# A change to a kernel

A Trainium2 kernel in raw Bass. Each change is traced through the code before it is run; then its result is given, and at the end why.

## The inputs

From the reference program:

~~~python
D_MODEL = 1024
BATCH = 1
SEQ = 1024
DEPTH = 1
N_HEADS = 8
HEAD_DIM = 64
ATT_WIDTH = N_HEADS * HEAD_DIM
PATTERNS = ((128, 1), (512, 4), (2048, 16))
SSM_GROUPS = 16
SSM_GROUP_CH = 16
SSM_WIDTH = SSM_GROUPS * SSM_GROUP_CH
SSM_STATE = 64
D_FF = 2048
CONV_W = 3
IN_WIDTH = 3 * ATT_WIDTH + SSM_WIDTH + 2 * D_MODEL
EPS = 1e-6
NEG_INF = -1e30
CHUNK = 128
A_GROUPS = 8
A_WIDTH = 512
A_HEAD = A_WIDTH // A_GROUPS
B_WIDTH = 512
CONV_WIDTH = 3
C_WIDTH = 512
POOL_WINDOWS = (2, 4, 8, 16)
C_GROUP = C_WIDTH // len(POOL_WINDOWS)
IN_TOTAL = 3 * A_WIDTH + 4 * B_WIDTH + 2 * C_WIDTH + 3 * D_MODEL
RMS_EPS = 1e-6
LN_EPS = 1e-5
_first_inputs = second_inputs
_narrow_inputs = second_inputs
_drawn_inputs = setup_inputs
def setup_inputs(seed=0):
    out = dict(first_inputs(seed))
    for name, value in second_inputs(seed + 1).items():
        if name != "x":
            out[name + "_2"] = value
    return out
def setup_inputs(seed=0):
    import zlib
    import numpy as np
    out = dict(_drawn_inputs(seed))
    spreads = {}
    factors = {'g_mix': 8.0,
     'b_gate': 8.0,
     'a_re': 64.0,
     'a_im': 46.8,
     'log_dt': 55.544,
     'b_re': 64.0,
     'b_im': 57.88,
     'c_re': 64.0,
     'c_im': 58.752,
     'b_glu': 8.0,
     'g_ffn': 5.034,
     'b_conv': 7.328}
    for name, (base, spread) in spreads.items():
        noise = np.random.default_rng([zlib.crc32(name.encode()), seed]).standard_normal(out[name].shape)
        drawn = base * np.exp(spread * noise) if base else spread * noise
        out[name] = __import__('jax').numpy.asarray(drawn.astype(out[name].dtype))
    for name, factor in factors.items():
        out[name] = (out[name] * factor).astype(out[name].dtype)
    return out
~~~

## The kernel

This version passes the check below. Parts that the changes do not touch are left out, as marked.

~~~python
from contextlib import ExitStack, contextmanager
import numpy as np
import concourse.bass as bass
from concourse import mybir
ACT = mybir.ActivationFunctionType
ALU = mybir.AluOpType
F32 = mybir.dt.float32
F32R = mybir.dt.float32r
P = 128
T = 1024
D = 1024
KD = D // P
HALF = 512
NB = 256
HEADS, HD = 8, 64
# ... lines 16 to 21 left out
CHUNK = 8
NCH = T // CHUNK
LOGC = 3
FF = 2048
CONV = 3
W2 = 512
K2 = W2 // P
# ... lines 29 to 33 left out
MASKED = -1e30
N_US, N_QKV, N_GATE, N_PROJ, N_OUT, N_FFN = 0, 1, 7, 15, 19, 23
N_V2, N_S, N_P, N_WO, N_END = 55, 57, 85, 97, 101
# ... lines 37 to 42 stand in the diff
UNITS = ([(kind, 0, p) for p in range(1, 8) for kind in ("fa", "fv")]
         + [("gate", g, j) for g in range(2) for j in range(4)]
         + [("xc", 0, 0), ("zc", 0, 0), ("gate", 2, 0), ("xc", 0, 1), ("gate", 2, 1), ("zc", 0, 1), ("gate", 2, 2)]
# ... lines 46 to 49 left out
UNIT_OF = {u: n for n, u in enumerate(UNITS)}
# ... lines 51 to 59 left out
PREP_STEPS = 24
S5_DVE = dict(zeros_ready=1, krylov_ready=2, ct_ready=4, read_out_ready=5, bu_read=6, x_ready=8, y_read=9, y_gated=11, y_low=13)
S5_ACT = dict(dt_ready=1, turn_ready=3, drive_ready=4, taps_ready=6, yc_ready=7, y_active=9, sig_ready=11, y_high=13)
def unit_of(i):
    return N_F + i if i < NF else N_S + i - NF
def blocks_before(n):
    return min(max(n - N_F, 0), NF) + min(max(n - N_S, 0), NS - NF)
def units_before(n):
# ... lines 68 to 74 stand in the diff
    return sum(KIND[i] == "gate" for i in range(n % 2, n + 1, 2))
ROWS_A = dict(b_ada=48, g_mix=8, b_gate=16, g_ffn=8, b_conv=16, c=8, a_re=8, a_im=8, d_skip=2, b_glu=2,
# ... lines 77 to 79 left out
    at, out = 0, {}
# ... lines 81 to 84 left out
AHEAD = 3
# ... lines 86 to 122 left out
def build(nc, a, out):
    ctx = ExitStack()
    with ctx:
        base = -(-nc.sbuf_base // 512) * 512
        kib = 1024
        def at(name, shape, offset, dt=F32):
            return nc.alloc_sbuf_tensor_at(name, shape, dt, offset=base + offset)
        fence = ctx.enter_context(nc.sbuf_tensor("fence", [P, (nc.sbuf_top - base) // 4], F32))
        act_h = at("act_h", [P, KD, T], 0, F32R)
        act_l = at("act_l", [P, KD, T], 32 * kib, F32R)
        w_h = at("w_h", [P, 2, KD, NB], 64 * kib, F32R)
        w_l = at("w_l", [P, 2, KD, NB], 80 * kib, F32R)
        in2_h = at("in2_h", [P, 4, T], 96 * kib, F32R)
        in2_l = at("in2_l", [P, 4, T], 112 * kib, F32R)
        raw = at("raw", [P, 2, KD, NB], 128 * kib)
# ... lines 138 to 148 left out
        mod = keep("mod", [P, 48])
# ... lines 150 to 153 left out
        late = spot[0]
# ... lines 155 to 181 left out
        h_t = at("h_t", [P, KD, T], 160 * kib)
# ... lines 183 to 241 left out
        two, three = 159 * kib, 191 * kib
        assert spot[0] <= two, spot[0] / kib
        vg = at("vg", [P, QB, W2], three)
        merged = at("merged", [P, KD, T], two)
        w7_h = at("w7_h", [P, NPRE, KD // 2, P], 64 * kib, F32R)
        w7_l = at("w7_l", [P, NPRE, KD // 2, P], 80 * kib, F32R)
        sums_s = at("sum1", [P, KD // 2, P], 78 * kib), at("sum2", [P, KD // 2, P], 94 * kib)
        sums_f = at("sum1_f", [P, KD // 2, P], late), at("sum2_f", [P, KD // 2, P], late + 2 * kib)
        tsum = [at("tb12", [P, KD // 2, 4, HALF], 96 * kib, F32R), at("tb34", [P, KD // 2, 4, HALF], two, F32R)]
        tsum_f = [at("tb12_f", [P, KD // 2, 4, HALF], 96 * kib), at("tb34_f", [P, KD // 2, 4, HALF], two)]
        quads = at("quads", [P, 2, KD, T], 0)
# ... lines 253 to 258 stand in the diff
        o_sq = at("o_sq", [P, LAST_C * P], 96 * kib)
        o_ssq = at("o_ssq", [P, 5, QB], 104 * kib)
        tiles = [(h, qb) for h in range(HEADS) for qb in range(QB - 1, -1, -1)]
        NT = len(tiles)
        NH = QB
        STAGED = 5
# ... lines 265 to 278 left out
        ps = ctx.enter_context(nc.psum_tensor("ps", [P, 4, T], F32))
# ... lines 280 to 285 left out
        f_d = nc.dram_tensor("f_scratch", [2, 2 * KD, P, T], F32).ap()
# ... lines 287 to 306 left out
        def pair(name, n=2):
            return [ctx.enter_context(nc.semaphore(f"{name}{i}")) for i in range(n)]
        ada_in, w_in_, ws_in = pair("ada_in"), pair("w_in"), pair("ws_in")
# ... lines 310 to 312 left out
        x_in, dt_in = pair("x_in", QB // 2), ctx.enter_context(nc.semaphore("dt_in"))
        ada0_in, x2_out = pair("ada0_in", len(ADA_PARTS)), pair("x2_out")
        c_in = ctx.enter_context(nc.semaphore("c_in"))
        f_out, h2_out = (s["s5_in"], 16 * 7), (s["s5_store"], 16 * (3 + 2 * CHUNK))
        f_in = (s["u_in"], 16 * CHUNK), (s["s5_load"], 16 * (CHUNK + 2))
        h2_back = (s["y_in"], 16 + 64), (s["y_spill"], 64), (s["vec_in"], 32)
        hs_in, sg_in, op_in, g2_out, sig_in = x_in[0:3], x_in[3], ada0_in[4], ada0_in[0:2], ada0_in[2:4]
# ... lines 320 to 322 left out
        def later(count):
            return 32 + count
        def beyond(sem, count):
# ... lines 326 to 333 stand in the diff
        def col_a(name, j=0, n=1):
            return cols_a[:, at_a[name] + j:at_a[name] + j + n]
        def col_b(name, j=0, n=1):
            return cols_b[:, at_b[name] + j:at_b[name] + j + n]
        def weights(name, col, n=NB, row=0, k=KD):
            w = a[name][0]
            return w[row:row + k * P, :].rearrange("(k p) n -> p k n", p=P)[:, :, col]
        def raw_of(n):
            return raw[:, 0 if N_GATE + 1 < n < N_PROJ + 2 else n % 2]
        def slot(i):
            return ps[:, i, :]
# ... lines 345 to 348 left out
        def bank_of(n, name):
            i = 4 * (n % 2) + "abed".index(name)
# ... lines 351 to 356 stand in the diff
            return h_streams[b][:]
        def first_of(c):
            return tsum_f[0][:, c // 2, 2 * (c % 2), :]
        def second_of(c):
            return tsum_f[0][:, c // 2, 2 * (c % 2) + 1, :]
        def quarter_of(i):
            return i // 2, slice(HALF * (i % 2), HALF * (i % 2) + HALF)
# ... lines 364 to 399 left out
        def _(sp):
# ... lines 401 to 410 left out
            def first(k, col):
                sp.dma_start(raw[:, k, :, :], weights("w_in", bass.ds(col, NB))).then_inc(w_in_[k], 16)
            def first_chunks(lo, hi, done):
                sp.dma_start(raw[:, 0, lo:hi, :],
                             weights("w_in", bass.ds(3 * ATT, NB), row=lo * P, k=hi - lo)).then_inc(done, 16)
# ... lines 416 to 422 left out
            sp.dma_start(h_d[KD - 2:KD].rearrange("c p t -> p c t"), h_t[:, KD - 2:KD, :]).then_inc(h_top_out[0], 16)
            first(1, 0)
            for m, name in enumerate(("b_re", "b_im")):
                sp.dma_start(b_in[:, m], a[name][0].rearrange("(t g) n c -> (g n) t c", g=2)).then_inc(s["s5_in"], 16)
            for m, name in enumerate(("c_re", "c_im")):
# ... lines 428 to 430 left out
            sp.dma_start(w_glu[:], a["w_glu"][0].rearrange("(k p) n -> p k n", p=P)).then_inc(s["s5_in"], 16)
            sp.dma_start(h_d[0:KD - 2].rearrange("c p t -> p c t"), h_t[:, 0:KD - 2, :]).then_inc(s["h_out"], 16)
# ... lines 433 to 439 stand in the diff
                else:
                    sp.wait_ge(s["w_split"], splits_before(n - 1))
                sp.sem_inc(s["passed"], 1)
                sp.dma_start(raw_of(n)[:, 0:kc, :],
                             weights(name, bass.ds(col, NB), row=row, k=kc)).then_inc(w_in_[k], 16)
# ... lines 445 to 489 left out
            def head(h):
                e, row = h % 2, slice(HD * (h % 2), HD * (h % 2) + HD)
# ... lines 492 to 608 left out
            def load_down(j):
                n, q = N_D + j, j // 4
                load(n, n % 2, "w_down", j % 4 * NB, row=q * W2, kc=K2)
# ... lines 612 to 616 left out
            def f_back(q, hl, dst, tok=slice(0, T)):
                sp.dma_start(dst.bitcast(F32), f_d[hl, 4 * q:4 * q + 4, :, tok].rearrange("c p t -> p c t"))\
                  .then_inc(f_in[q % 2][0], 16)
            for j in range(4):
                load_up(j)
            for n in range(NF):
# ... lines 623 to 626 left out
                if n == NF - 1:
                    sp.wait_ge(*beyond(f_out, 32 * (KD - 1)))
                    for th in range(2):
                        sp.wait_ge(s["prod_done"], NPRE * n + 1 + th)
# ... lines 631 to 633 left out
                elif KIND[n] == "fa":
                    f_store(UNITS[n][2] - 1)
            sp.wait_ge(s["prod_done"], NPRE * (NF - 1) + 5)
            sp.wait_ge(*beyond(h2_out, 32))
            def h_back2(i, c):
                sp.dma_start(h_t[:, c, :], h2_d[c].rearrange("c p t -> p c t")).then_inc(h2_back[i][0], 16)
            for i in range(2):
                h_back2(i, slice(2 * i, 2 * i + 2))
            load_down(2)
# ... lines 643 to 650 stand in the diff
                load_down(j)
# ... lines 652 to 664 stand in the diff
            for h in range(2):
                for c in range(K2):
# ... lines 667 to 788 left out
        def _(pool):
# ... lines 790 to 818 left out
                pool_step = Steps(pool, s["staged"])
# ... lines 820 to 853 left out
            stage_step = Steps(pool, s["staged"])
# ... lines 855 to 891 left out
            def unit_weights(i):
                n = unit_of(i)
                w = raw[:, n % 2]
                w11, w12, w21, w22 = (w[:, k:KD:2, P * h:P * h + P] for h in range(2) for k in range(2))
                sum1, sum2 = sums_f if i < NF else sums_s
                pool.wait_ge(w_in_[n % 2], 16 * (n // 2 + 1))
                if i:
                    pool.wait_ge(s["w7_done"], NPRE * i)
                    pool.wait_ge(s["sum_done"], 4 * i)
                if i == NF:
                    pool.wait_ge(s["gemm"], units_before(N_V2) + 3)
                nc.gpsimd.tensor_tensor(sum1[:], w21, w22, ALU.add).then_inc(s["sum_done"], 1)
                pool.wait_ge(s["sum_done"], 4 * i + 1)
                nc.gpsimd.tensor_tensor(sum2[:], sum1[:], w11, ALU.subtract).then_inc(s["sum_done"], 1)
                nc.gpsimd.tensor_tensor(w21, w11, w21, ALU.subtract).then_inc(s["sum_done"], 1)
                pool.wait_ge(s["sum_done"], 4 * i + 3)
                for o, x in enumerate((sum2[:], w11, sum1[:], w22, w21, w12, w12)):
                    if o == 6:
                        pool.wait_ge(s["w7_done"], NPRE * i + 6)
                        nc.gpsimd.tensor_tensor(w12, w12, sum2[:], ALU.subtract).then_inc(s["sum_done"], 1)
                        pool.wait_ge(s["sum_done"], 4 * i + 4)
                    pool.wait_ge(s["w7_high"], NPRE * i + o + 1)
                    nc.gpsimd.tensor_tensor(w7_l[:, SLOTS[o]], x, w7_h[:, SLOTS[o]].bitcast(F32), ALU.subtract)\
                      .then_inc(s["w7_done"], 1)
            def single_behind(n, m, i, kc):
                pool.wait_ge(s["prod_done"], NPRE * (i - 1) + (5 if m else 2))
# ... lines 918 to 926 stand in the diff
                late_half_first(n)
            for i in range(NF, NS):
# ... lines 929 to 952 left out
        def _(pe):
# ... lines 954 to 970 left out
            def product_pair(slots, k, kc, high, low, ready, base=0, split=None, head=None, within={}):
                for c in range(kc):
# ... lines 973 to 985 left out
                    for i in range(4):
# ... lines 987 to 992 left out
                        for p, (w, x) in enumerate(((w_h, high), (w_h, low), (w_l, high))):
                            last = nc.tensor.matmul(slot(slots[cg])[:, tok], w[:, k, c, P * cg:P * cg + P], x[:, c, tok],
                                                    start=(c == 0 and p == 0), stop=(c == kc - 1 and p == 2),
                                                    skip_group_check=True)
                        if c == kc - 1 and i % 2:
                            last.then_inc(s["gemm"], 1)
            def rows_chunk(dst, k, t0, t, c):
                tok = slice((t0 + t) * P, (t0 + t + 1) * P)
                for p, (w, x) in enumerate(((w_h, act_h), (w_h, act_l), (w_l, act_h))):
                    last = nc.tensor.matmul(dst[:, NB * t:NB * t + NB], x[:, c, tok], w[:, k, c, :],
                                            start=(c == 0 and p == 0), stop=(c == KD - 1 and p == 2),
                                            skip_group_check=True)
# ... lines 1005 to 1010 left out
            def split_done(n):
                pe.wait_ge(s["w_split"], splits_before(n) + 1)
# ... lines 1013 to 1224 left out
            def values(u):
# ... lines 1226 to 1240 left out
                for j in range(2):
                    first, second = 4 * u + 2 * j, 4 * u + 2 * j + 1
# ... lines 1243 to 1294 left out
            for cg in range(2):
                product(slot(2 + cg), 0, cg, KD, act_h, act_l).then_inc(s["gemm"], 1)
            for th in range(2):
                for u in range(4):
                    if th == 0:
                        split_done(N_OUT + 2 + u // 2)
# ... lines 1301 to 1306 left out
                    product_half(slot(u), 1 - u // 2, u % 2, KD, act_h, act_l, th, after=after)\
                        .then_inc(s["gemm"] if th else s["first_half"], 1)
            def seventh(n, o, bank, high, low, first, ready=None):
# ... lines 1310 to 1316 stand in the diff
                                                skip_group_check=True)
                last.then_inc(s["prod_done"], 1)
            def quarter_tokens(x, odd, th):
                return lambda c: x[:, 2 * c + odd, HALF * th:HALF * th + HALF]
            def sums(i, hl):
                return lambda c: tsum[i // 2][:, c, 2 * (i % 2) + hl, :]
# ... lines 1323 to 1328 left out
            def unit(n, early=0):
                fresh = n in (0, NF)
# ... lines 1331 to 1390 left out
            product_half(slot(0), 1, 0, KD, act_h, act_l, 1, each=s["u_ready"], base=U_FFN + KD).then_inc(s["gemm"], 1)
            product_half(slot(1), 1, 1, KD, act_h, act_l, 1).then_inc(s["gemm"], 1)
            product_half(slot(2), 0, 0, KD, act_h, act_l, 1).then_inc(s["gemm"], 1)
            product(slot(3), 0, 1, KD, act_h, act_l).then_inc(s["gemm"], 1)
            for n in range(NF):
                unit(n)
            def down_half(dst, q, cg, k, th, rest=None, after={}):
                tok = slice(HALF * th, HALF * th + HALF)
                for c in range(K2):
                    if rest is not None and c == K2 // 2:
                        split_done(rest)
                    high, low = down_operand(q, c, tok)
                    for p, (w, x) in enumerate(((w_h, high), (w_h, low), (w_l, high))):
                        last = nc.tensor.matmul(dst[:, tok], w[:, k, c, P * cg:P * cg + P], x,
                                                start=(c == 0 and p == 0), stop=(c == K2 - 1 and p == 2))
# ... lines 1406 to 1418 stand in the diff
                    else:
                        pe.wait_ge(s["down_read"], AHEAD + 8 * q + u - 3)
# ... lines 1421 to 1426 stand in the diff
                for u in range(4, KD):
                    n = N_D + 12 + u // 2
                    after = {}
                    if th == 0:
                        if u == 4:
                            pe.wait_ge(s["down_read"], AHEAD + 8 * 3 + 1)
# ... lines 1433 to 1442 left out
            def rows_of(h, b, t):
                bank = V2_BANKS[h][t]
                return ps[:, bank // 2, HALF * (bank % 2) + NB * b:HALF * (bank % 2) + NB * b + NB]
            def rows_tile(h, b, t, c):
                tok = slice((4 * h + t) * P, (4 * h + t + 1) * P)
                for p, (w, x) in enumerate(((w_h, act_h), (w_h, act_l), (w_l, act_h))):
                    last = nc.tensor.matmul(rows_of(h, b, t), x[:, c, tok], w[:, 1 - b, c, :],
                                            start=(c == 0 and p == 0), stop=(c == KD - 1 and p == 2),
                                            skip_group_check=True)
# ... lines 1452 to 1494 left out
            def branch_product(m, cg):
                dst = slot(2 * (m % 2) + cg)
                for th in range(2):
                    for c in range(K2):
                        high, low = operand(m // 4, c, th)
# ... lines 1500 to 1565 left out
        def _(act):
# ... lines 1567 to 1771 left out
            def weights_high(i, o):
                n = unit_of(i)
                w = raw[:, n % 2]
                w11, w12, w21, w22 = (w[:, k:KD:2, P * h:P * h + P] for h in range(2) for k in range(2))
                sum1, sum2 = sums_f if i < NF else sums_s
                src, need = ((sum2[:], 2), (w11, 0), (sum1[:], 2), (w22, 0), (w21, 3), (w12, 0), (w12, 4))[o]
                act.wait_ge(w_in_[n % 2], 16 * (n // 2 + 1))
                if need:
                    act.wait_ge(s["sum_done"], 4 * i + need)
                if i == 0:
                    act.wait_ge(s["gemm"], units_before(N_FFN) + (2 if o < 3 else 4))
                elif i == NF:
                    act.wait_ge(s["gemm"], units_before(N_V2) + (3 if o < 3 else 4))
                else:
                    act.wait_ge(s["prod_done"], NPRE * (i - 1) + o + 1)
                A.activation(w7_h[:, SLOTS[o]], src, ACT.Copy).then_inc(s["w7_high"], 1)
            def part(n, i, func, sem, dst=None):
                if i == 0:
                    act.wait_ge(s["prod_done"], NPRE * n + 6)
                    act.wait_ge(s["r_done"], n + 1)
                    A.activation(dst if dst is not None else quad(n, 0), bank_of(n, "a"), func).then_inc(s["c11_act"], 1)
                    act.wait_ge(s["c11_act"], n + 1 - units_of(TIMES_FIRST, n))
                    return
                act.wait_ge(s["c_done"], 3 * n + {3: 1, 2: 2, 1: 3}[i])
# ... lines 1796 to 1802 stand in the diff
                if o == 0:
                    act.wait_ge(s["prod_done"], NPRE * n + 2)
                    if n not in (0, 1, NF, NF + 1):
                        act.wait_ge(*released(n - 2))
                    A.activation(quad(n, 0), bank_of(n, "a"), ACT.Copy).then_inc(s["p_copied"], 1)
                else:
                    act.wait_ge(s["prod_done"], NPRE * n + 3)
                    A.activation(quad(n, 3), bank_of(n, "e"), ACT.Copy).then_inc(s["p_copied"], 1)
            def conv_first(p, cg):
                c = 2 * p + cg
                if p:
                    act.wait_ge(*beyond(f_out, 32 * p))
# ... lines 1815 to 1840 left out
            for n in range(NF):
# ... lines 1842 to 1879 left out
                if kind == "fa":
                    act.wait_ge(*row_free(n))
                    part(n, 0, ACT.Copy, None, r3[:, 0, 0:HALF])
# ... lines 1883 to 1887 left out
                    f_high(p, 1)
                if more:
# ... lines 1890 to 1895 stand in the diff
                A.activation(slot(c % 4)[:, tok] if c else acc[:], h_t[:, c, tok], ACT.Square).then_inc(s["sq_ready"], 1)
            def h_out2(half):
                act.wait_ge(s["down_read"], AHEAD + 24 + (12 if half else 4))
                act.dma_start(x2_d[4 * half:4 * half + 4].rearrange("c p t -> p c t"), h_t[:, 4 * half:4 * half + 4, :])\
                   .then_inc(x2_out[half], 16)
            def root2(th, src):
                act.wait_ge(s["sums_ready"], 3 + th)
                A.activation(stat[:, 0, 4 * th:4 * th + 4], src, ACT.Sqrt, scale=1.0 / D, bias=eps_sq[:])\
# ... lines 1904 to 1913 left out
            norm_high(U_IN2, slice(0, HALF), lambda c: norm_buf[c % 2], None,
                      {1: lambda: square2(5, 1), 3: lambda: square2(6, 1), 5: lambda: square2(7, 1)},
                      place=first_of)
# ... lines 1917 to 1945 left out
            for n in range(NF, NS):
# ... lines 1947 to 1969 left out
                def place(i):
# ... lines 1971 to 2004 left out
        def _(dve):
# ... lines 2006 to 2218 left out
                v.tensor_copy(prob_t_of(t)[:, 0:HALF], slot(2)[:, 0:HALF]).then_inc(s["ptc0"], 1)
# ... lines 2220 to 2329 left out
            def add_square(c, th=None):
# ... lines 2331 to 2334 left out
                src = sq[:, c % 2, tok] if c < 4 else slot(c % 4)[:, tok]
# ... lines 2336 to 2360 left out
            sum_step = Steps(dve, s["t_sum"])
            def token_sums(phase, b):
                first, x11, x12, x21, x22 = tsum_f[1], *(tsum_f[0][:, b, i, :] for i in range(4))
                t3, t4 = first[:, b, 1, :], first[:, b, 3, :]
                if phase:
                    dve.wait_ge(x2_out[b // 2], 16)
                else:
                    dve.wait_ge(*beyond(h2_out, 32))
                sum_step(v.tensor_tensor(t3, x22, x12, ALU.subtract))
                sum_step(v.tensor_tensor(x12, x12, x11, ALU.subtract))
# ... lines 2371 to 2377 stand in the diff
                if n not in (0, 1, NF, NF + 1):
                    dve.wait_ge(*released(n - 2))
                dve.wait_ge(s["prod_done"], NPRE * n + 2)
                dve.wait_ge(s["p_copied"], 2 * n + 1)
                v.tensor_tensor(quad(n, 1), bank_of(n, "b"), quad(n, 0), ALU.add).then_inc(s["q_done"], 1)
            def out_of(n, i):
                if KIND[n] in ROWS_FIRST:
                    cg, tok = quarter_of(i)
                    return r3[:, cg, tok]
                return quad(n, i)
            def middle(n):
                dve.wait_ge(s["prod_done"], NPRE * n + 5)
# ... lines 2390 to 2397 left out
            def last_sum(n):
                dve.wait_ge(s["prod_done"], NPRE * n + 7)
# ... lines 2400 to 2415 left out
            def conv_rest(p, cg):
                dve.wait_ge(s["acc_ready"], 2 * p + 2 - cg)
                a, row = r3[:, cg, :], r3[:, 2 + cg, :]
                for j in range(1, CONV):
                    ins = v.scalar_tensor_tensor(row[:, j:T], a[:, 0:T - j], col_b("w_conv", j * (FF // P) + 2 * p + cg), row[:, j:T],
# ... lines 2421 to 2466 left out
                if kind == "fv":
                    multiplied(n, 2, 1, last=True)
# ... lines 2469 to 2475 stand in the diff
                        dve.wait_ge(*beyond(h2_back[u // 2], 16))
                    if u == 0:
                        dve.wait_ge(s["down_read"], AHEAD + 8 * q)
                    v.scalar_tensor_tensor(h_t[:, u, :], slot(u % 4), mod[:, 5 * KD + u:5 * KD + u + 1], h_t[:, u, :],
                                           ALU.mult, ALU.add).then_inc(s["down_read"], 1)
                    if last and u == 1:
                        dve.wait_ge(s["sq_ready"], 13)
# ... lines 2483 to 2488 stand in the diff
                 .then_inc(s["sq_used"], 1)
            def add_squares(c):
# ... lines 2491 to 2498 left out
            def residual2(u, th):
# ... lines 2500 to 2502 left out
                else:
                    dve.wait_ge(s["gemm"], base_d + 8 * 3 + u + 1)
                v.scalar_tensor_tensor(h_t[:, u, tok], slot(u % 4)[:, tok], mod[:, 5 * KD + u:5 * KD + u + 1], h_t[:, u, tok],
                                       ALU.mult, ALU.add).then_inc(s["down_read"], 1)
            def root_on_diagonal(count, row, cols, d):
# ... lines 2508 to 2515 stand in the diff
            step(v.tensor_scalar(final_sq[:], final_sq[:], RMS_EPS, None, ALU.add))
            quarter(3, True)
# ... lines 2518 to 2533 left out
            dve.wait_ge(s["gemm"], units_before(N_V2))
# ... lines 2535 to 2545 left out
            def normalised_rows(tiles):
# ... lines 2547 to 2550 left out
                for t in tiles:
# ... lines 2552 to 2554 left out
                    ins = v.tensor_tensor(vg[:, t, :], vg[:, t, :], ln_b[:], ALU.add)
# ... lines 2556 to 2566 left out
            def window_sums(c, levels):
# ... lines 2568 to 2575 left out
                for j in levels:
                    h = 2**j
                    src, dst = r3[:, 3 - j % 2 if j else c % 2, :], r3[:, 2 + j % 2, :]
                    step(v.tensor_copy(dst[:, 0:h], src[:, 0:h]))
                    step(v.tensor_tensor(dst[:, h:T], src[:, h:T], src[:, 0:T - h], ALU.add))
            def windows(c):
                x, src = r3[:, c % 2, :], r3[:, 2 + c % 2, :]
# ... lines 2583 to 2600 left out
            def gated_rows(n, row):
                kinds = ("z", "zb", "zc")
                dve.wait_ge(s["c11_act"], n + 1 - units_of(TIMES_FIRST, n))
                for i, (q, count) in enumerate(((0, 0), (3, 1), (2, 2), (1, 3))):
                    if count:
                        dve.wait_ge(s["z_act"], 3 * (units_of(kinds, n) - 1) + count)
                    ins = times(n, row, q)
# ... lines 2608 to 2769 left out
~~~

## The check

Each version is built for the chip and then run in the instruction-level simulator with its race detector on. The run must end, and the outputs must be finite and agree with the reference within bounds. A version can fail by a data race, a semaphore race, a deadlock, NaN or inf, wrong values, a read of memory that it has not written, or a refusal by the build. The simulator fills memory that was never written with NaN and refuses most reads of bytes that still belong to an earlier tile.

## Change 1, to the kernel above

~~~diff
--- before.py
+++ after.py
@@ -37,6 +37,7 @@
 N_F = N_FFN + 2
 NF = 14
 N_D = N_F + NF
+N_DB, DB = N_D + 4, 4
 NS, NPRE = NF + N_P - N_S, 7
 SLOTS = (4, 5, 6, 0, 1, 2, 3)
 T_ORDER = (2, 0, 1, 3)
@@ -68,7 +69,7 @@
     n -= blocks_before(n)
     return 2 * n if n <= N_PROJ else 30 + 4 * (n - N_PROJ) if n <= N_OUT else 2 * n + 8
 def splits_before(n):
-    return n - blocks_before(n)
+    return n - blocks_before(n) - min(max(n - N_DB, 0), DB)
 def units_of(kinds, n):
     return sum(k in kinds for k in KIND[:n + 1])
 def same_side(n):
@@ -253,6 +254,7 @@
         h_streams = [at(f"h_stream{b}", [P, 2, HALF], (68 + 8 * b) * kib) for b in range(4)]
         diag_f = at("diag_f", [P, QB // 2, P], 192 * kib)
         r3 = at("r3", [P, 4, T], three)
+        block_quads = at("block_quads0", [P, 4, HALF], 192 * kib), at("block_quads1", [P, 4, HALF], late)
         y_t = at("y_t", [P, KD, T], 160 * kib)
         o_row = at("o_row", [P, 2, D], 192 * kib)
         g_row = at("g_row", [P, D], 200 * kib)
@@ -326,8 +328,11 @@
             return sem[0], sem[1] + count
         rden_out, rden_in, rden_ready, o_norm = (s["const_in"], 16), (s["h_out"], 16), (s["colt_read"], 1), (s["c_ready"], 6)
         h_top_out, y_back = (s["y_in"], 0), (s["y_in"], 16)
+        block_low, block_high, block_sum = (s["staged"], PREP_STEPS + STAGED * HEADS), (s["p_ready"], NT), (s["pt1"], NT // 2)
+        block_prod, block_copy, block_step = (s["s_ready"], NT), (s["ptshort"], NT // 2), (s["ptc0"], NT // 2)
+        f_first = (s["y_spill"], 64 + 16)
         w_first, wst_masked = (s["wst_masked"], 0), (s["wst_masked"], 2)
-        op_ready = (op_in, later(64)), beyond(f_in[0], 64 + 32 + 32), (op_in, later(64 + 32))
+        op_ready = (op_in, later(64)), beyond(f_in[0], 64 + 64 + 32 + 32), (op_in, later(64 + 32))
         at_a, n_a = places(ROWS_A)
         at_b, n_b = places(ROWS_B)
         assert n_a == P
@@ -351,6 +356,30 @@
             return ps[:, i // 2, HALF * (i % 2):HALF * (i % 2) + HALF]
         def extra_of(n):
             return slot(2 * (n % 2) + 1)
+        def block_weights(n):
+            w = raw[:, n % 2]
+            w11, w12, w21, w22 = (w[:, k:K2:2, P * h:P * h + P] for h in range(2) for k in range(2))
+            return w11, w12, w21, w22, *(w[:, K2 + i, :].rearrange("p (b n) -> p b n", b=2) for i in range(4))
+        def block_sources(n):
+            w11, w12, w21, w22, sum1, less1, sum2, less2 = block_weights(n)
+            return sum2, w11, sum1, w22, less1, w12, less2
+        def block_place(w, n, o):
+            return w[:, n % 2, o, :].rearrange("p (b n) -> p b n", b=2)
+        def block_bank(j, name):
+            i = 4 * (j % 2) + "abed".index(name)
+            return ps[:, i // 2, HALF * (i % 2):HALF * (i % 2) + HALF]
+        def block_quad(j, i):
+            return block_quads[j % 2][:, i, :]
+        def block_part(b, k):
+            return 4 * b + 2 * k + 1
+        def block_tokens(hl, i, b):
+            if i < 2:
+                return tsum[0][:, 2 * b + i, hl, :]
+            return (act_h, act_l)[hl][:, 4 * b + 1 if i == 2 else 4 + 2 * b, HALF:T]
+        def block_full(i, b):
+            if i < 2:
+                return tsum_f[0][:, 2 * b + i, 1, :]
+            return quads[:, 1, 4 * b + 1 if i == 2 else 4 + 2 * b, HALF:T]
         def quad(n, i):
             return quads[:, n % 2, 2 * i, HALF:T]
         def h_stream(b):
@@ -433,7 +462,9 @@
             for sem in [s[n] for n in RAISED] + gate_out:
                 sp.sem_inc(sem, AHEAD)
             def load(n, k, name, col, row=0, kc=KD):
-                if N_F <= n - 2 < N_D or N_S <= n - 2 < N_P:
+                if N_DB <= n - 2 < N_DB + DB:
+                    sp.wait_ge(*beyond(block_low, NPRE * (n - 2 - N_DB + 1)))
+                elif N_F <= n - 2 < N_D or N_S <= n - 2 < N_P:
                     sp.wait_ge(s["w7_done"], NPRE * blocks_before(n - 1))
                 elif N_GATE + 1 < n < N_PROJ + 2:
                     sp.wait_ge(s["w_split"], splits_before(n))
@@ -643,8 +674,10 @@
             f_store(KD - 1)
             load_down(3)
             sp.wait_ge(s["prod_done"], NPRE * NF)
-            for hl in range(2):
-                f_back(1, hl, (act_h, act_l)[hl][:, 1:KD:2, :])
+            for b, done in enumerate((f_first[0], f_in[1][0])):
+                for hl in range(2):
+                    sp.dma_start((act_h, act_l)[hl][:, 4 * b + 1:4 * b + 4:2, :].bitcast(F32),
+                                 f_d[hl, 4 + 2 * b:6 + 2 * b].rearrange("c p t -> p c t")).then_inc(done, 16)
             sp.wait_ge(*beyond(f_out, 32 * KD))
             h_back2(2, slice(4, KD))
             for j in range(4, 7):
@@ -652,13 +685,19 @@
             base_d = units_before(N_D)
             sp.wait_ge(s["gemm"], base_d + KD)
             sp.wait_ge(s["x_used"], NF // 2)
-            for hl in range(2):
-                f_back(2, hl, (act_h, act_l)[hl][:, 0:KD:2, :])
-            load_down(7)
-            sp.wait_ge(s["gemm"], base_d + KD + 1)
+            def f_third(c, tok):
+                for hl in range(2):
+                    sp.dma_start((act_h, act_l)[hl][:, 2 * c:2 * c + 3:2, tok].bitcast(F32),
+                                 f_d[hl, 8 + c:10 + c, :, tok].rearrange("c p t -> p c t")).then_inc(f_in[0][0], 16)
+            f_third(0, slice(0, T))
+            f_third(2, slice(0, HALF))
+            for j in range(7, 10):
+                load_down(j)
+            sp.wait_ge(s["gemm"], base_d + 2 * KD)
+            f_third(2, slice(HALF, T))
             for hl in range(2):
                 f_back(3, hl, (in2_h, in2_l)[hl][:])
-            for j in range(8, 16):
+            for j in range(10, 16):
                 load_down(j)
             sp.dma_start(ln_g[:], a["ln_g_2"].partition_broadcast(P).rearrange("p a n -> p (a n)")).then_inc(s["late_in"], 16)
             sp.dma_start(ln_b[:], a["ln_b_2"].partition_broadcast(P).rearrange("p a n -> p (a n)")).then_inc(s["late_in"], 16)
@@ -918,9 +957,17 @@
                 split(n, n % 2, 16 * (n // 2 + 1), None, kc)
             for i in range(NF):
                 unit_weights(i)
+            def block_lows(j):
+                n = N_DB + j
+                for o, x in enumerate(block_sources(n)):
+                    pool.wait_ge(*beyond(block_high, NPRE * j + o + 1))
+                    nc.gpsimd.tensor_tensor(block_place(w_l, n, o), x, block_place(w_h, n, o).bitcast(F32), ALU.subtract)\
+                      .then_inc(block_low[0], 1)
             for j in range(16):
                 if j < 2:
                     single_behind(N_D + j, j, NF, K2)
+                elif N_DB <= N_D + j < N_DB + DB:
+                    block_lows(N_D + j - N_DB)
                 else:
                     single(N_D + j, K2)
             for n in (N_V2, N_V2 + 1):
@@ -1310,7 +1357,7 @@
                 pe.wait_ge(s["w7_done"], NPRE * n + o + 1)
                 for c in range(KD // 2):
                     if ready is not None:
-                        pe.wait_ge(s["t_low"], (16 if n >= NF else 0) + 4 * c + ready)
+                        pe.wait_ge(s["t_low"], (24 if n >= NF else 0) + 4 * c + ready)
                     for p, (w, x) in enumerate(((w7_h, high), (w7_h, low), (w7_l, high))):
                         last = nc.tensor.matmul(bank_of(n, bank), w[:, SLOTS[o], c, :], x(c),
                                                 start=(first and c == 0 and p == 0), stop=(c == KD // 2 - 1 and p == 2),
@@ -1406,13 +1453,52 @@
                     if c in after:
                         after[c]()
                 return last
-            for q in range(4):
-                for u in range(4 if q == 3 else KD):
+            def block_product(j, o, bank, high, low, first, ready=None):
+                n = N_DB + j
+                pe.wait_ge(*beyond(block_low, NPRE * j + o + 1))
+                for b in range(2):
+                    if ready is not None:
+                        pe.wait_ge(s["t_low"], 16 + 4 * b + ready)
+                    for p, (w, x) in enumerate(((w_h, high), (w_h, low), (w_l, high))):
+                        last = nc.tensor.matmul(block_bank(j, bank), w[:, n % 2, o, P * b:P * b + P], x(b),
+                                                start=(first and b == 0 and p == 0), stop=(b == 1 and p == 2),
+                                                skip_group_check=True)
+                if o < NPRE - 1:
+                    last.then_inc(block_prod[0], 1)
+                else:
+                    last.then_inc(s["gemm"], 2)
+            def block_plain(x, k, th):
+                return lambda b: x[:, block_part(b, k), HALF * th:HALF * th + HALF]
+            def block_sums(i, hl):
+                return lambda b: block_tokens(hl, i, b)
+            def block_unit(j):
+                def bank_free(drained, step):
+                    if j < 2:
+                        pe.wait_ge(s["down_read"], AHEAD + 2 * j + drained)
+                    else:
+                        pe.wait_ge(*beyond(block_step, 9 * (j - 2) + step))
+                fresh = j == 0
+                bank_free(5, 2)
+                block_product(j, 0, "b", block_sums(1, 0), block_sums(1, 1), True, 3 if fresh else None)
+                bank_free(5, 7)
+                block_product(j, 1, "a", block_plain(act_h, 0, 0), block_plain(act_l, 0, 0), True)
+                bank_free(6, 8)
+                block_product(j, 2, "e", block_sums(0, 0), block_sums(0, 1), True, 2 if fresh else None)
+                bank_free(6, 4)
+                block_product(j, 3, "d", block_sums(3, 0), block_sums(3, 1), True, 4 if fresh else None)
+                pe.wait_ge(*beyond(block_step, 9 * j + 1))
+                block_product(j, 4, "b", block_sums(2, 0), block_sums(2, 1), False, 1 if fresh else None)
+                pe.wait_ge(*beyond(block_copy, 2 * j + 1))
+                block_product(j, 5, "a", block_plain(act_h, 1, 0), block_plain(act_l, 1, 0), False)
+                pe.wait_ge(*beyond(block_copy, 2 * j + 2))
+                block_product(j, 6, "e", block_plain(act_h, 1, 1), block_plain(act_l, 1, 1), False)
+            def plain_quarter(q, units):
+                for u in units:
                     n = N_D + 4 * q + u // 2
                     if u % 2 == 0:
                         split_done(n)
                     if u == 0:
-                        pe.wait_ge(*beyond(f_in[q % 2], 32 + 32 * (q // 2) + (0 if q % 2 else 32)))
+                        pe.wait_ge(*beyond(f_in[q % 2], 64))
                     if q == 0 and u < 4:
                         pe.wait_ge(s["c_done"], 3 * (NF - 1 + u // 2))
                         c11_out(NF - 2 + u // 2)
@@ -1421,6 +1507,22 @@
                     for th in range(2):
                         last = down_half(slot(u % 4), q, u % 2, n % 2, th)
                     last.then_inc(s["gemm"], 1)
+            plain_quarter(0, range(KD))
+            for j in range(DB):
+                block_unit(j)
+            for th in range(2):
+                pe.wait_ge(*beyond(f_in[0], 64 + 64 + 32 * th))
+                for u in range(4):
+                    n = N_D + 8 + u // 2
+                    if th == 0:
+                        if u % 2 == 0:
+                            split_done(n)
+                        pe.wait_ge(*beyond(block_step, 9 * (2 + u // 2) + 7 + u % 2))
+                    last = down_half(slot(u), 2, u % 2, n % 2, th)
+                    if th:
+                        last.then_inc(s["gemm"], 1)
+            plain_quarter(2, range(4, KD))
+            plain_quarter(3, range(4))
             def spread(count, dst, d):
                 everywhere(count, dst, d).then_inc(s["rstd_ready"], 1)
             for th in range(2):
@@ -1796,7 +1898,7 @@
                 A.activation(dst if dst is not None else quad(n, i), quad(n, i), func).then_inc(sem, 1)
             def sums_high(phase, b):
                 for j, i in enumerate(T_ORDER):
-                    act.wait_ge(s["t_sum"], 16 * phase + 4 * b + (1, 2, 4, 4)[j])
+                    act.wait_ge(s["t_sum"], 28 * phase + 4 * b + (1, 2, 4, 4)[j])
                     A.activation(tsum[i // 2][:, b, 2 * (i % 2), :], tsum_f[i // 2][:, b, 2 * (i % 2) + 1, :], ACT.Copy)\
                      .then_inc(s["t_high"], 1)
             def copies(n, o):
@@ -1890,6 +1992,36 @@
                     weights_high(n + 1, 6)
             for cg in range(2):
                 f_high(KD - 1, cg)
+            def block_sums_high(b):
+                for j, i in enumerate(T_ORDER):
+                    act.wait_ge(s["t_sum"], 16 + 6 * b + (3, 4, 6, 6)[j])
+                    A.activation(block_tokens(0, i, b), block_full(i, b), ACT.Copy).then_inc(s["t_high"], 1)
+            def block_weights_high(j):
+                n = N_DB + j
+                act.wait_ge(w_in_[n % 2], 16 * (n // 2 + 1))
+                for o, x in enumerate(block_sources(n)):
+                    if (3, 0, 1, 0, 2, 0, 4)[o]:
+                        act.wait_ge(*beyond(block_sum, 4 * j + (3, 0, 1, 0, 2, 0, 4)[o]))
+                    if j < 2 or o == NPRE - 1:
+                        act.wait_ge(s["gemm"], units_before(n - 1))
+                    else:
+                        act.wait_ge(*beyond(block_prod, (NPRE - 1) * (j - 2) + o + 1))
+                    A.activation(block_place(w_h, n, o), x, ACT.Copy).then_inc(block_high[0], 1)
+            def block_copies(j):
+                if j < 2:
+                    act.wait_ge(*beyond(f_out, 32 * KD))
+                for i, (bank, place, step) in enumerate((("a", 0, 2), ("e", 3, 5))):
+                    act.wait_ge(*beyond(block_prod, (NPRE - 1) * j + 2 + i))
+                    if j >= 2:
+                        act.wait_ge(*beyond(block_step, 9 * (j - 2) + step))
+                    A.activation(block_quad(j, place), block_bank(j, bank), ACT.Copy).then_inc(block_copy[0], 1)
+            for b in range(2):
+                block_sums_high(b)
+            block_weights_high(0)
+            for j in range(DB):
+                block_copies(j)
+                if j + 1 < DB:
+                    block_weights_high(j + 1)
             def square2(c, th=None):
                 tok = slice(0, T) if th is None else slice(HALF * th, HALF * th + HALF)
                 act.wait_ge(s["down_read"], AHEAD + 24 + c + 1 + (4 if th else 0))
@@ -2371,7 +2503,7 @@
                 sum_step(v.tensor_tensor(x22, x22, x12, ALU.subtract))
                 sum_step(v.tensor_tensor(t4, x22, x21, ALU.subtract))
                 for j, i in enumerate(T_ORDER):
-                    dve.wait_ge(s["t_high"], 16 * phase + 4 * b + j + 1)
+                    dve.wait_ge(s["t_high"], 24 * phase + 4 * b + j + 1)
                     v.tensor_tensor(tsum[i // 2][:, b, 2 * (i % 2) + 1, :], tsum_f[i // 2][:, b, 2 * (i % 2) + 1, :],
                                     tsum[i // 2][:, b, 2 * (i % 2), :].bitcast(F32), ALU.subtract).then_inc(s["t_low"], 1)
             def from_first(n):
@@ -2469,7 +2601,71 @@
             for cg in range(2):
                 f_low(KD - 1, cg)
             base_d = units_before(N_D)
-            def quarter(q, last):
+            def block_token_sums(b):
+                dve.wait_ge(*beyond(f_in[1] if b else f_first, 32))
+                x11, x12, x21, x22 = (tsum_f[0][:, 2 * b + k, th, :] for k in range(2) for th in range(2))
+                t3, t4 = (block_full(i, b) for i in (2, 3))
+                for k in range(2):
+                    row = block_part(b, k)
+                    ins = v.tensor_tensor(tsum_f[0][:, 2 * b + k, 0:2, :].rearrange("p h t -> p (h t)"),
+                                          act_h[:, row, :].bitcast(F32), act_l[:, row, :].bitcast(F32), ALU.add)
+                    if k:
+                        sum_step(ins)
+                    else:
+                        ins.then_inc(s["t_sum"], 1)
+                        sum_step.n += 1
+                sum_step(v.tensor_tensor(t3, x22, x12, ALU.subtract))
+                sum_step(v.tensor_tensor(x12, x12, x11, ALU.subtract))
+                sum_step(v.tensor_tensor(x22, x22, x12, ALU.subtract))
+                sum_step(v.tensor_tensor(t4, x22, x21, ALU.subtract))
+            def block_tokens_low(b):
+                for j, i in enumerate(T_ORDER):
+                    dve.wait_ge(s["t_high"], 16 + 4 * b + j + 1)
+                    v.tensor_tensor(block_tokens(1, i, b), block_full(i, b), block_tokens(0, i, b).bitcast(F32), ALU.subtract).then_inc(s["t_low"], 1)
+            def block_weight_sums(j):
+                n = N_DB + j
+                w11, w12, w21, w22, sum1, less1, sum2, less2 = block_weights(n)
+                dve.wait_ge(w_in_[n % 2], 16 * (n // 2 + 1))
+                v.tensor_tensor(sum1, w21, w22, ALU.add).then_inc(block_sum[0], 1)
+                v.tensor_tensor(less1, w11, w21, ALU.subtract).then_inc(block_sum[0], 1)
+                dve.wait_ge(*beyond(block_sum, 4 * j + 1))
+                v.tensor_tensor(sum2, sum1, w11, ALU.subtract).then_inc(block_sum[0], 1)
+                dve.wait_ge(*beyond(block_sum, 4 * j + 3))
+                v.tensor_tensor(less2, w12, sum2, ALU.subtract).then_inc(block_sum[0], 1)
+            def block_out(j):
+                def done(ins):
+                    ins.then_inc(block_step[0], 1)
+                def onto(i, src):
+                    cg, tok = quarter_of(i)
+                    c = 2 * j + cg
+                    done(v.scalar_tensor_tensor(h_t[:, c, tok], src, mod[:, 5 * KD + c:5 * KD + c + 1], h_t[:, c, tok],
+                                                ALU.mult, ALU.add))
+                dve.wait_ge(*beyond(block_prod, (NPRE - 1) * j + 2))
+                dve.wait_ge(*beyond(block_copy, 2 * j + 1))
+                done(v.tensor_tensor(block_quad(j, 1), block_bank(j, "b"), block_quad(j, 0), ALU.add))
+                dve.wait_ge(*beyond(block_prod, (NPRE - 1) * j + 5))
+                done(v.tensor_tensor(block_quad(j, 2), block_bank(j, "b"), block_quad(j, 0), ALU.add))
+                dve.wait_ge(*beyond(block_copy, 2 * j + 2))
+                dve.wait_ge(*beyond(block_step, 9 * j + 2))
+                done(v.tensor_tensor(block_quad(j, 3), block_quad(j, 2), block_quad(j, 3), ALU.add))
+                done(v.tensor_tensor(block_quad(j, 2), block_quad(j, 2), block_bank(j, "d"), ALU.subtract))
+                dve.wait_ge(*beyond(block_step, 9 * j + 3))
+                onto(3, block_quad(j, 3))
+                dve.wait_ge(*beyond(block_step, 9 * j + 4))
+                onto(2, block_quad(j, 2))
+                dve.wait_ge(*beyond(block_prod, (NPRE - 1) * j + 6))
+                onto(0, block_bank(j, "a"))
+                dve.wait_ge(s["gemm"], base_d + KD + 2 * j + 2)
+                done(v.tensor_tensor(block_quad(j, 1), block_bank(j, "e"), block_quad(j, 1), ALU.add))
+                dve.wait_ge(*beyond(block_step, 9 * j + 8))
+                onto(1, block_quad(j, 1))
+                if j + 2 < DB:
+                    block_weight_sums(j + 2)
+                dve.wait_ge(*beyond(block_step, 9 * j + 9))
+                dve.sem_inc(s["down_read"], 2)
+            behind_first = {0: lambda: block_token_sums(0), 1: lambda: block_tokens_low(0), 2: lambda: block_token_sums(1),
+                            3: lambda: block_tokens_low(1), 4: lambda: block_weight_sums(0), 5: lambda: block_weight_sums(1)}
+            def quarter(q, last, behind={}):
                 for u in range(4 if last else KD):
                     dve.wait_ge(s["gemm"], base_d + 8 * q + u + 1)
                     if q == 0 and u in (0, 2, 4):
@@ -2483,6 +2679,8 @@
                         v.tensor_scalar(acc[:], acc[:], final_sq[:, 0:1], None, ALU.mult).then_inc(s["sq_used"], 1)
                     if last and u >= 1:
                         add_squares(u)
+                    if u in behind:
+                        behind[u]()
             def add_scaled(c, th, src):
                 tok = slice(0, T) if th is None else slice(HALF * th, HALF * th + HALF)
                 v.scalar_tensor_tensor(acc[:, tok], src, final_sq[:, c:c + 1], acc[:, tok], ALU.mult, ALU.add)\
@@ -2508,8 +2706,11 @@
                 dve.wait_ge(s["std_ready"], count)
                 step(v.reciprocal(stat[:, row, cols], stat[:, row - 1, cols]))
                 on_diagonal(d, stat[:, row, cols])
-            for q in range(3):
-                quarter(q, False)
+            quarter(0, False, behind_first)
+            dve.wait_ge(s["down_read"], AHEAD + KD)
+            for j in range(DB):
+                block_out(j)
+            quarter(2, False)
             dve.wait_ge(*beyond(f_out, 32 * KD))
             step(v.tensor_tensor(gain2[:], col_b("g_final", 0, KD), col_b("norm_g_2", 0, KD), ALU.mult))
             step(v.tensor_tensor(final_sq[:], col_b("g_final", 0, KD), col_b("g_final", 0, KD), ALU.mult))
~~~

### Trace

1. The hunks in order.
- Constants: N_DB = 43, DB = 4, so units 43 to 46 (down quarter 1) become block units.
- `splits_before` subtracts those units.
- `block_quads` go at 192 KiB and at `late`, 8 KiB each.
- New semaphore bases: staged 64, p_ready 64, pt1 32, s_ready 64, ptshort 32, ptc0 32, y_spill 80. `op_ready` rises to 192.
- Helper views are added over raw, w_h, w_l, tsum, act, and PSUM banks a, b, e, d.
- `load` waits on `block_low`.
- SP: quarter 1 loads on y_spill and f_in[1]; `f_third` loads on f_in[0]; quarter 3 is delayed.
- Pool gains `block_lows`.
- The `t_low` base becomes 24.
- PE gains `block_unit`, and quarter 2 is split by token half.
- ACT: t_sum base 28, block highs and copies.
- DVE: t_high base 24, token sums, weight sums, `block_out`.

2. Do the shifted bases match the counts? Phase 0 does 4 steps for each of 4 b, so t_sum is 16. `block_token_sums` adds 6 for each of 2 b, giving 28. t_high and t_low get 16 + 8 = 24. All three constants agree.

3. Weight algebra. `block_weight_sums` gives sum1 = w21+w22 (1), less1 = w11-w21 (2), sum2 = sum1-w11 (3), less2 = w12-sum2 (4). ACT's needs (3,0,1,0,2,0,4) match the source order sum2, w11, sum1, w22, less1, w12, less2. These are the same seven operands as `unit_weights`. The sums sit in raw rows 4 to 7, while `load_down` fills rows 0 to 3, so nothing collides. `block_place` has o at most 6 of KD = 8, and 2x128 = 256 columns fit.

4. Raw and w_h reuse. Load n = 45 waits block_low 7, n = 46 waits 14, n = 47 waits 21, n = 48 waits 28. Each is after Pool read the old slot, and Pool follows ACT's highs. ACT at j = 0 waits gemm `units_before(42)` = base_d+6, after PE's unit 41 in slot 1. At j = 2, `block_prod` 1 to 6 guards pieces 0 to 5, and gemm guards piece 6. Closed.

5. PSUM banks. Unit j = 0 uses slots 0 and 1: a and b wait down_read AHEAD+5 (u = 4 drained slot 0), e and d wait AHEAD+6. j = 1 waits 7 and 8 for slots 2 and 3. For j = 2, b waits step 2 (its second read), a step 7, e step 8, d step 4. These are exactly the DVE reads in `block_out`, numbered 1 to 9. The second writes of b, a and e wait step 1 and copies 1 and 2. Quarter 2 waits 9·2+7 for slot 0 and up to 9·3+8 for slot 3. The banks are ordered.

6. Deadlock? DVE's behind_first[0] waits y_spill 112, whose DMAs need only prod_done 98 and earlier SP work. DVE does `block_tokens_low(0)` at u = 1, after ACT had t_sum 19 to 22. Weight sums 0 and 1 come at u = 4 and 5, before PE's block unit needs them. SP's load 48 waits block_low 28, fed by ACT's j = 3 highs, which need PE's unit 1 products, DVE sums and load 46. Load 46 stands earlier on SP. No cycle.

7. y_spill holds `h_back2(1)` (64 to 80) and then two quarter 1 DMAs (80 to 112). Can DVE's wait of 80 at u = 2 be met by the wrong DMA? DVE waited 112 in behind_first[0] at u = 0, and 112 is the total of everything issued. The later 80 is already certain, so the sharing is harmless.

8. f_in[1]: `b = 1` adds 32, and DVE waits 32 at u = 2. `f_back(3)` adds 32 only after gemm base_d+16, which follows PE's block products and therefore the DVE sums. PE waits 64 in quarter 3, the total. Closed.

9. f_in[0] (u_in). Quarter 0 brings 64, and PE waits 64 before its gemm increments. SP then waits gemm base_d+KD and issues `f_third(0, slice(0, T))`, two DMAs (to 96), and `f_third(2, slice(0, HALF))`, two more (to 128). After loads 7 to 9 it runs `sp.wait_ge(s["gemm"], base_d + 2 * KD)` and `f_third(2, slice(HALF, T))`, to 160. PE runs `pe.wait_ge(*beyond(f_in[0], 64 + 64 + 32 * th))`, so 128 at th = 0 and 160 at th = 1.
Can the wait of 128 be met by the last pair? PE reaches it right after the block product that raises gemm to base_d+16, the same increment that releases SP's last pair. Nothing makes the last pair wait for PE to pass 128.

10. Does anything make SP know that the first four DMAs have landed before it issues the last pair? Its waits are block_low 14, 21 and 28, and gemm. The chain behind them (PE, ACT, Pool, DVE) never waits f_in[0] at 96 or 128: the block units read odd act rows, tsum, and even rows 4 and 6 in the second half. All SP DMAs share a queue, but the Trainium skill's DMA page says completion is not FIFO per issuing engine and that two DMAs in flight on one semaphore can fill each other's count. With one early DMA missing (112) and one late DMA landed (128), PE passes and reads act row 0 or 2 unloaded. The removed code kept this discipline: `sp.wait_ge(s["gemm"], base_d + KD + 1)` stood before `f_back(3)` on the f_in[1] that quarter 1 had used, so PE had already passed its wait. The new split has no such wait. `load` is printed and holds none; lines 612 to 616 after `load_down` are not shown.

11. Remaining places. `block_quads0` lies over r3, and ACT waits f_out 32·KD before writing; closed. `block_quads1` extends to late+8 KiB, and apart from `sums_f` its neighbours are in omitted lines. `down_operand` for quarter 0 is also omitted, so its overlap with tsum indices 0:2 and act rows 4 and 6 cannot be settled. Deferring only the second half of rows 4 and 6 fits the layout. Operands are legal: DVE and ACT touch PSUM, Pool touches only SBUF, and each DVE op has at most one PSUM tensor.

12. Weighing. The arithmetic, banks and progress hold. The one open fault is PE's wait for 128 on u_in, which the later `f_third(2, slice(HALF, T))` increments can meet in place of the earlier ones. It belongs to the race detector, and likely shows as a semaphore race rather than wrong values, since the early DMAs would normally have landed long before. The forecast is a semaphore race.

Verdict before the run: it fails with a semaphore race (chance of passing: 20 in 100).

### Result

The version passed the check. It also gave the right result on a Trainium2 chip.

## Why change 1 passed

A near version read memory that it had not written, or went out of bounds:

~~~text
RuntimeError: Attempt to read data for sbuf tensor h_t_89 (id: 47) accessed memory that's potentially conflicting with
  - block_quads_177 (line 130, 
~~~

From that version to this one:

~~~diff
--- before.py
+++ after.py
@@ -255,5 +255,5 @@
         diag_f = at("diag_f", [P, QB // 2, P], 192 * kib)
         r3 = at("r3", [P, 4, T], three)
-        block_quads = at("block_quads", [P, 2, 4, HALF], three)
+        block_quads = at("block_quads0", [P, 4, HALF], 192 * kib), at("block_quads1", [P, 4, HALF], late)
         y_t = at("y_t", [P, KD, T], 160 * kib)
         o_row = at("o_row", [P, 2, D], 192 * kib)
@@ -370,5 +370,5 @@
             return ps[:, i // 2, HALF * (i % 2):HALF * (i % 2) + HALF]
         def block_quad(j, i):
-            return block_quads[:, j % 2, i, :]
+            return block_quads[j % 2][:, i, :]
         def block_part(b, k):
             return 4 * b + 2 * k + 1
~~~

The tightest place is the scratch beside the residual. `h_t` is `[P, KD, T]` float32 at 160 KiB: 32 KiB per partition, ending at 192 KiB. `three` is 191 KiB. The near version's `block_quads` began there, so the first 256 columns of its quad 0 lay over `h_t[:, 7, 768:1024]`, while down quarter 1 still needs `h_t`. The message names exactly `h_t` and `block_quads`; which read stopped is not printed. Here `block_quads0` fills 192 to 200 KiB, and `block_quads1` goes to `late`. `block_quads0` still overlaps `r3`, and `act.wait_ge(*beyond(f_out, 32 * KD))` holds its first writes until the f stores are done.

The shared `u_in` count is also ordered. The last `f_third` pair waits for gemm `base_d + 2 * KD`. That needs the block unit on n = 46, whose weights come from `load_down(7)`, issued on SP after the first four `f_third` DMAs. All have 128 partitions outermost, so k = 16. By the DMA skill page each engine's increment lands only after its earlier writes. Load 46 at its full count therefore implies the first four are in. Whether the race detector uses this argument is not shown.

The trace in hindsight. Step 10 says "The chain behind them (PE, ACT, Pool, DVE) never waits f_in[0] at 96 or 128", which is true of direct waits. Its conclusion, "With one early DMA missing (112) and one late DMA landed (128), PE passes", is false. It looked only for a direct wait and took the page's non-FIFO warning as covering this case. That warning's example is a later k = 1 DMA after a k = 16 one. `for j in range(7, 10): load_down(j)` stands between the pairs, and `block_weights_high(3)` waits `act.wait_ge(w_in_[n % 2], 16 * (n // 2 + 1))` for n = 46. That load uses all 16 engines behind the first four DMAs, so the last pair cannot stand in for them at 128. The comparison with the removed gemm wait missed this replacement, and step 12 inherited the false fault.

Step 11 checked `block_quads0` against `r3` but never added up 160 + 32 = 192 KiB for `h_t`, the boundary that decided the near version. Steps 2 to 8 recount correctly.

To carry over. When two batches of DMAs share a semaphore, look for a later full-width load on the same queue whose completion gates the second batch before calling it a race. When scratch moves next to a live tensor placed by hand, add up the tensor's end in bytes, especially where an older buffer already overlaps its tail.
